# Gate products on the Strassen–Winograd path: weight sums built by accumulating DMA, products reordered, pacing rates and DMA scratch size adjusted

A Trainium2 kernel in Tile, reviewed for correctness before it was run.

## The reference

~~~python
import jax, jax.numpy as jnp
from jax import lax
import numpy as np
D_MODEL = 2048
BATCH = 1
SEQ = 256
DEPTH = 2
HEAD_DIM = 128
ROPE_THETA = 10000.0
BLOCK_Q = 128
EPS = 1e-6
NEG_INF = -1e30
A_HEADS = 8
A_KV_HEADS = 2
IDX_HEADS = 16
IDX_DIM = 128
IDX_TOPK = 256
CONV_CH = 1024
CONV_WIDTH = 31
C_HEADS = 8
N_BRANCH = 3
A_WIDTH = A_HEADS * HEAD_DIM
A_KV_WIDTH = A_KV_HEADS * HEAD_DIM
C_WIDTH = C_HEADS * HEAD_DIM
SPLITS = (A_WIDTH, A_KV_WIDTH, A_KV_WIDTH, A_WIDTH,
          IDX_HEADS * IDX_DIM, IDX_DIM, IDX_HEADS,
          2 * CONV_CH, CONV_CH,
          C_WIDTH, C_WIDTH, C_WIDTH, C_WIDTH,
          N_BRANCH * D_MODEL)
IN_WIDTH = sum(SPLITS)
kernel_name = "hybrid_dsa_conformer_stickbreak_block"
def rms_norm(x, w):
    xf = x.astype(jnp.float32)
    y = xf * lax.rsqrt(jnp.mean(xf * xf, axis=-1, keepdims=True) + EPS)
    return (y * w.astype(jnp.float32)).astype(x.dtype)
def layer_norm(x, w, b):
    xf = x.astype(jnp.float32)
    mu = jnp.mean(xf, axis=-1, keepdims=True)
    var = jnp.mean(jnp.square(xf - mu), axis=-1, keepdims=True)
    y = (xf - mu) * lax.rsqrt(var + EPS)
    return (y * w.astype(jnp.float32) + b.astype(jnp.float32)).astype(x.dtype)
def rope_tables(seq, dim):
    inv = 1.0 / (ROPE_THETA ** (jnp.arange(0, dim, 2, dtype=jnp.float32) / dim))
    ang = jnp.arange(seq, dtype=jnp.float32)[:, None] * inv[None, :]
    return jnp.cos(ang), jnp.sin(ang)
def apply_rope(x, cos, sin):
    half = x.shape[-1] // 2
    xf = x.astype(jnp.float32)
    x1, x2 = xf[..., :half], xf[..., half:]
    c, s = cos[None, :, None, :], sin[None, :, None, :]
    return jnp.concatenate([x1 * c - x2 * s, x2 * c + x1 * s], axis=-1).astype(x.dtype)
def split_points():
    return [int(o) for o in np.cumsum(np.array(SPLITS))[:-1]]
def dsa_attention(q, k, v, qi, ki, wi, top_k):
    b, s, h, dh = q.shape
    g = h // A_KV_HEADS
    gather = jax.vmap(lambda arr, ids: arr[ids])
    outs = []
    for start in range(0, s, BLOCK_Q):
        end = start + BLOCK_Q
        tq = start + jnp.arange(BLOCK_Q)
        causal = jnp.arange(end)[None, :] <= tq[:, None]
        rel = jnp.einsum('bthd,bsd->bhts', qi[:, start:end].astype(jnp.float32), ki[:, :end].astype(jnp.float32))
        score = jnp.einsum('bhts,bth->bts', jax.nn.relu(rel), wi[:, start:end].astype(jnp.float32))
        score = jnp.where(causal[None], score, NEG_INF)
        kk = min(top_k, end)
        _, idx = lax.top_k(score, kk)
        valid = idx <= tq[None, :, None]
        ks = gather(k, idx)
        vs = gather(v, idx)
        qb = q[:, start:end].reshape(b, BLOCK_Q, A_KV_HEADS, g, dh)
        logits = jnp.einsum('btcgd,btncd->btcgn', qb.astype(jnp.float32), ks.astype(jnp.float32)) * (dh ** -0.5)
        logits = jnp.where(valid[:, :, None, None, :], logits, NEG_INF)
        p = jax.nn.softmax(logits, axis=-1)
        o = jnp.einsum('btcgn,btncd->btcgd', p.astype(v.dtype), vs)
        outs.append(o.reshape(b, BLOCK_Q, h * dh))
    return jnp.concatenate(outs, axis=1)
def stick_breaking_attention(q, k, v):
    b, s, h, dh = q.shape
    outs = []
    for start in range(0, s, BLOCK_Q):
        end = start + BLOCK_Q
        tq = start + jnp.arange(BLOCK_Q)
        strict = (jnp.arange(end)[None, :] < tq[:, None])[None, None]
        z = jnp.einsum('bthd,bshd->bhts', q[:, start:end].astype(jnp.float32), k[:, :end].astype(jnp.float32)) * (dh ** -0.5)
        log_beta = jax.nn.log_sigmoid(z)
        log_keep = jnp.where(strict, jax.nn.log_sigmoid(-z), 0.0)
        after = lax.cumsum(log_keep, axis=3, reverse=True) - log_keep
        a = jnp.where(strict, jnp.exp(log_beta + after), 0.0)
        o = jnp.einsum('bhts,bshd->bthd', a.astype(v.dtype), v[:, :end])
        outs.append(o.reshape(b, BLOCK_Q, h * dh))
    return jnp.concatenate(outs, axis=1)
def conformer_conv(u, conv_w, conv_b, ln_w, ln_b):
    a, gt = jnp.split(u, 2, axis=-1)
    y = a * jax.nn.sigmoid(gt)
    y = lax.conv_general_dilated(y, conv_w.astype(y.dtype), window_strides=(1,),
                                 padding=[(CONV_WIDTH - 1, 0)],
                                 dimension_numbers=('NWC', 'WIO', 'NWC'),
                                 feature_group_count=CONV_CH) + conv_b
    y = layer_norm(y, ln_w, ln_b)
    return jax.nn.silu(y)
def hybrid_layer(x, norm_w, w_in, conv_w, conv_b, cln_w, cln_b, w_a_out, w_b_out, w_c_out, w_out, cos, sin, top_k):
    b, s, _ = x.shape
    h = rms_norm(x, norm_w)
    proj = h @ w_in
    (qa, ka, va, za, qi, ki, wi, ub, zb, qc, kc, vc, zc, gates) = jnp.split(proj, split_points(), axis=-1)
    qa = apply_rope(qa.reshape(b, s, A_HEADS, HEAD_DIM), cos, sin)
    ka = apply_rope(ka.reshape(b, s, A_KV_HEADS, HEAD_DIM), cos, sin)
    va = va.reshape(b, s, A_KV_HEADS, HEAD_DIM)
    qi = apply_rope(qi.reshape(b, s, IDX_HEADS, IDX_DIM), cos, sin)
    ki = apply_rope(ki.reshape(b, s, 1, IDX_DIM), cos, sin)[:, :, 0]
    wi = wi * (IDX_HEADS ** -0.5) * (IDX_DIM ** -0.5)
    y_a = (dsa_attention(qa, ka, va, qi, ki, wi, top_k) * jax.nn.silu(za)) @ w_a_out
    y_b = (conformer_conv(ub, conv_w, conv_b, cln_w, cln_b) * jax.nn.silu(zb)) @ w_b_out
    qc = qc.reshape(b, s, C_HEADS, HEAD_DIM)
    kc = kc.reshape(b, s, C_HEADS, HEAD_DIM)
    vc = vc.reshape(b, s, C_HEADS, HEAD_DIM)
    y_c = (stick_breaking_attention(qc, kc, vc) * jax.nn.silu(zc)) @ w_c_out
    g = jax.nn.sigmoid(gates).reshape(b, s, N_BRANCH, D_MODEL)
    merged = g[:, :, 0] * y_a + g[:, :, 1] * y_b + g[:, :, 2] * y_c
    return x + merged @ w_out
def setup_inputs(seed: int = 0) -> dict:
    key = jax.random.key(seed)
    ks = jax.random.split(key, 14)
    f32 = jnp.float32
    nrm = lambda k, shape, scale: jax.random.normal(k, shape, f32) * scale
    return {
        "x": nrm(ks[0], (BATCH, SEQ, D_MODEL), 1.0),
        "norm_w": 1.0 + nrm(ks[1], (DEPTH, D_MODEL), 0.02),
        "w_in": nrm(ks[2], (DEPTH, D_MODEL, IN_WIDTH), D_MODEL ** -0.5),
        "conv_w": nrm(ks[3], (DEPTH, CONV_WIDTH, 1, CONV_CH), CONV_WIDTH ** -0.5),
        "conv_b": nrm(ks[4], (DEPTH, CONV_CH), 0.01),
        "conv_ln_w": 1.0 + nrm(ks[5], (DEPTH, CONV_CH), 0.02),
        "conv_ln_b": nrm(ks[6], (DEPTH, CONV_CH), 0.01),
        "w_a_out": nrm(ks[7], (DEPTH, A_WIDTH, D_MODEL), A_WIDTH ** -0.5),
        "w_b_out": nrm(ks[8], (DEPTH, CONV_CH, D_MODEL), CONV_CH ** -0.5),
        "w_c_out": nrm(ks[9], (DEPTH, C_WIDTH, D_MODEL), C_WIDTH ** -0.5),
        "w_out": nrm(ks[10], (DEPTH, D_MODEL, D_MODEL), (2.0 * D_MODEL) ** -0.5),
        "final_norm_w": 1.0 + nrm(ks[11], (D_MODEL,), 0.02),
    }
def reference(x, norm_w, w_in, conv_w, conv_b, conv_ln_w, conv_ln_b, w_a_out, w_b_out, w_c_out, w_out, final_norm_w):
    seq = x.shape[1]
    top_k = min(IDX_TOPK, seq // 4)
    cos, sin = rope_tables(seq, HEAD_DIM)
    for i in range(DEPTH):
        x = hybrid_layer(x, norm_w[i], w_in[i], conv_w[i], conv_b[i], conv_ln_w[i], conv_ln_b[i],
                         w_a_out[i], w_b_out[i], w_c_out[i], w_out[i], cos, sin, top_k)
    return rms_norm(x, final_norm_w)
_drawn_inputs = setup_inputs
def setup_inputs(seed=0):
    import zlib
    import numpy as np
    out = dict(_drawn_inputs(seed))
    spreads = {}
    factors = {'norm_w': 4.499, 'conv_b': 8.0, 'conv_ln_w': 8.0, 'conv_ln_b': 8.0, 'final_norm_w': 2.91}
    for name, (base, spread) in spreads.items():
        noise = np.random.default_rng([zlib.crc32(name.encode()), seed]).standard_normal(out[name].shape)
        drawn = base * np.exp(spread * noise) if base else spread * noise
        out[name] = __import__('jax').numpy.asarray(drawn.astype(out[name].dtype))
    for name, factor in factors.items():
        out[name] = (out[name] * factor).astype(out[name].dtype)
    return out
~~~

## The kernel before

This version passed the check below.

Parts that the change does not touch are left out, as marked.

~~~python
from contextlib import ExitStack, nullcontext
from functools import partial
import concourse.bass as bass
import concourse.tile as tile
from concourse import mybir
from concourse._compat import with_exitstack
F32 = mybir.dt.float32
F32R = mybir.dt.float32r
U16 = mybir.dt.uint16
AF = mybir.ActivationFunctionType
ALU = mybir.AluOpType
AX = mybir.AxisListType
P = 128
S = 256
NT = S // P
D = 2048
KD = D // P
CW = 1024
KC = CW // P
DEPTH = 2
NH = 8
NIH = 16
TOPK = 64
TAPS = 31
PRE = 2
EV, EV2 = (3,), (5,)
URGENT = 10 ** 6
EPS = 1e-6
NEG = -1e30
TAKEN = -3e38
RATES = (1.2, 1.1, 2.1)
LEAD = 4
TURN = (8, 6)
FAST = ((0, 0), (0, 1))
SCALE = float(128 ** -0.5)
WI_SCALE = float(16 ** -0.5 * 128 ** -0.5)
O_QA, O_KA, O_VA, O_ZA = 0, 1024, 1280, 1536
O_QI, O_KI, O_WI = 2560, 4608, 4736
O_UA, O_UG, O_ZB = 4752, 5776, 6800
O_QC, O_KC, O_VC, O_ZC, O_G = 7824, 8848, 9872, 10896, 11920
P_CW, P_CB, P_LW, P_LB, P_END = 0, 248, 256, 264, 272
C_NW, C_ID, C_ONE, C_CB, C_SM, C_UP, C_MEAN, C_COS, C_SIN, C_PR = (
    0, 32, 160, 288, 544, 672, 800, 928, 1184, 1440)
C_END = C_PR + DEPTH * P_END
@with_exitstack
def trunk(ctx: ExitStack, tc: tile.TileContext, x, xt, w_in, w_a, w_b, w_c, w_out,
          fnw, consts, out):
    nc = tc.nc
    cp = ctx.enter_context(tc.tile_pool(name="consts", bufs=1))
    wp = ctx.enter_context(tc.tile_pool(name="weights", bufs=1))
    sp = ctx.enter_context(tc.tile_pool(name="slots", bufs=1))
    tp = ctx.enter_context(tc.tile_pool(name="temps", bufs=1))
    dp = ctx.enter_context(tc.tile_pool(name="scratch", bufs=1, space=bass.MemoryType.DRAM))
    ap = ctx.enter_context(tc.tile_pool(name="acc", bufs=2, space=bass.MemoryType.PSUM))
    mp = ctx.enter_context(tc.tile_pool(name="mm", bufs=2, space=bass.MemoryType.PSUM))
    cst = cp.tile([P, C_END], F32, name="cst")
    xin = x.rearrange("(t p) d -> p t d", p=P)
    first = [None]
    def queued():
        return tc.issue_after(first[0].ins) if first[0] is not None else nullcontext()
    idle = tp.tile([P, P], F32, tag="dg", bufs=1, name="idle")
    nc.vector.memset(idle, 0.0)
    eps = cp.tile([P, 1], F32, name="eps")
    nc.vector.memset(eps, EPS)
    ident = cst[:, C_ID:C_ID + P]
    upper = cst[:, C_UP:C_UP + P]
    ones = cst[:, C_ONE:C_ONE + P]
    mean_w = cst[:, C_MEAN:C_MEAN + P]
    upper_r, ones_r = (cp.tile([P, P], F32R, name=n) for n in ("upper_r", "ones_r"))
    def heads(a, n):
# ... lines 71 to 74 left out
    uid = [0]
    def nm(s):
        uid[0] += 1
        return f"{s}_{uid[0]}"
    def slot(dt=F32):
        return sp.tile([P, KC, S], dt, tag="s8", bufs=12, name=nm("s8"))
    def big():
        return [slot(), slot()]
    def at(b, k):
        return b[k // KC][:, k % KC, :]
    def parts(n, own=()):
        own = list(own)
# ... lines 87 to 91 left out
    def lo(b, k, n=1, ts=slice(0, S)):
        return part(b, 1, k, n, ts)
    def split_at(b, k, n, src, ts=slice(0, S)):
        split(hi(b, k, n, ts), lo(b, k, n, ts), src)
    def mm_tile():
        return mp.tile([P, 1024], F32, tag="mm", name=nm("mm"))
    def acc_tile():
        return ap.tile([P, 2, 512], F32, tag="acc", name=nm("acc"))
    def t4(dt=F32):
        return tp.tile([P, 1024], dt, tag="t4", bufs=6, name=nm("t4"))
    def ev():
        return tp.tile([P, 512], F32, tag="ev", bufs=3, name=nm("ev"))
    def small(w=16, bufs=8):
        return tp.tile([P, w], F32, tag=f"sm{w}", bufs=bufs, name=nm("sm"))
# ... lines 106 to 108 left out
    def advance(e):
        try:
            e[1] = count[0] + next(e[0])
        except StopIteration:
            (stages if e in stages else turns).remove(e)
    turns = []
    def background(mm):
        for e in turns + stages[:2]:
            if e[1] <= count[0]:
                with tc.issue_after(mm.ins):
                    advance(e)
                break
# ... lines 121 to 123 left out
    def words(slots):
        if slots:
            both = sp.tile([P, 4096], U16, tag="s8", bufs=12, name=nm("s8"))
            return both[:, :2048], both[:, 2048:]
        return tuple(tp.tile([P, 2048], U16, tag="t4", bufs=6, name=nm("t4")) for _ in range(2))
    def turn_in(src, dst, then=None, slots=True):
        own, cols = words(slots)
        rows = own.rearrange("p (t w d) -> p t w d", t=NT, w=2)
        s16 = src.bitcast(U16).rearrange("p t (d w) -> p t d w", w=2)
        with tc.high_priority():
            for i in range(2):
                nc.scalar.copy(rows[:, :, i, :], s16[:, :, :, i])
        def steps():
            yield TURN[0]
            for t in range(NT):
                nc.sync.dma_start(cols.rearrange("p (g t) -> p g t", g=8)[:, :, t * P:(t + 1) * P],
                                  own[:, t * 1024:(t + 1) * 1024], transpose=True)
            yield TURN[1]
            halves_ = cols.rearrange("p (w f t) -> p w f t", w=2, f=4)
            into = own.bitcast(F32).rearrange("p (f t) -> p f t", f=4) if dst is None else dst
            d16 = into.bitcast(U16).rearrange("p f (t w) -> p f t w", w=2)
            nc.vector.tensor_copy(d16[:, :, :, 1], halves_[:, 1])
            nc.scalar.copy(d16[:, :, :, 0], halves_[:, 0])
            if dst is None:
                then(into, cols.bitcast(F32).rearrange("p (f t) -> p f t", f=4))
            elif then is not None:
                then()
        turns.append([steps(), count[0] + 0])
        advance(turns[-1])
    def start(gen):
        stages.append([gen, 0])
    def finish():
        while stages:
            advance(stages[0])
    hold = [False]
    def drain(after):
        if hold[0]:
            return
        while waiting and waiting[0][0] <= 0:
            with tc.issue_after(after.ins):
                for f in waiting.pop(0)[1]:
                    f()
            break
        for it in waiting:
            it[0] -= 1
    def flush():
        while waiting:
            for f in waiting.pop(0)[1]:
                f()
    newest = [None]
    landed = [None]
    lows = [None]
    def paced(dst, src):
        mark, copy = small(3, 12), small(5, 4)
        with tc.high_priority():
            nc.scalar.copy(mark, landed[0][:, 0, 0:3])
        seen = nc.gpsimd.tensor_copy(copy[:, :3], mark)
        with tc.issue_after(seen.ins):
            nc.gpsimd.dma_start(dst, src)
    def operands(shape):
        return tuple(wp.tile(shape, F32R, tag=t, bufs=3, name=nm(t)) for t in ("wh", "wl"))
    def load_unit(w, k0, kn, segs, dst=None):
        n = sum(c for _, c in segs)
        raw = wp.tile([P, kn, n], F32, tag="raw", bufs=6, name=nm("raw"))
        if dst is None:
            dst = operands([P, kn, n])
        count[0] += 1
        with tc.high_priority():
            o = 0
            for c0, c in segs:
                src = w[k0 * P:(k0 + kn) * P, c0:c0 + c].rearrange("(k p) c -> p k c", p=P)
                if count[0] == 2:
                    nc.scalar.dma_start(raw[:, :, o:o + c], src)
                else:
                    with queued():
                        dma = nc.sync.dma_start(raw[:, :, o:o + c], src)
                    if count[0] <= 9:
                        first[0] = dma
                o += c
            if count[0] == 9:
                with queued():
                    first[0] = nc.sync.dma_start(cst[:, C_ID:], consts[:, C_ID:])
        return (raw, *dst)
    def high(u):
        with tc.high_priority():
            nc.scalar.copy(u[1], u[0])
        landed[0] = u[1].bitcast(F32)
    def low(u):
        with tc.high_priority():
            sub = nc.vector.tensor_sub(u[2], u[0], u[1].bitcast(F32))
        lows[0] = sub
        drain(sub)
    def unit(*args, **kw):
        u = load_unit(*args, **kw)
        high(u)
        low(u)
        return u[1:]
    def mult(o, lhsT, rhs, start, stop):
        newest[0] = nc.tensor.matmul(o, lhsT, rhs, start=start, stop=stop, skip_group_check=True)
        return newest[0]
    def chunk_T(w, c0, n, act, nk, t0=0):
        acc = acc_tile()
        nf = n // P
        nt = S - t0
        ku = min(8, 1024 // n)
        for k0 in range(0, nk, ku):
            wh, wl = unit(w, k0, ku, [(c0, n)])
            for k in range(ku):
                both = act[(k0 + k) // 4][:, (k0 + k) % 4, :, t0:]
                for f in range(nf):
                    mult(acc[:, f, :2 * nt].rearrange("p (w t) -> p w t", w=2), wh[:, k, f * P:(f + 1) * P],
                         both, k0 + k == 0, False)
            for k in range(ku):
                for f in range(nf):
                    mm = mult(acc[:, f, :nt], wl[:, k, f * P:(f + 1) * P], hi(act, k0 + k)[:, 0, t0:],
                              False, k0 + k == nk - 1)
            background(mm)
        return acc[:, :nf, :2 * nt]
    def total(acc, dst):
        with tc.high_priority():
            nt = acc.shape[2] // 2
            nc.scalar.copy(dst, acc[:, :, nt:])
            nc.vector.tensor_add(dst, acc[:, :, :nt], dst)
    def summed(acc):
        nf = acc.shape[1]
# ... lines 249 to 269 left out
    def token_products(accs, n, w_, act, k0, ku, nk, ts):
# ... lines 271 to 276 left out
        return mm
    def chunk_steps(w, segs, act, nk, ku=2):
        acc = acc_tile()
        n = sum(c for _, c in segs)
        accs = [acc[:, t, :] for t in range(NT)]
        for k0 in range(0, nk, ku):
            background(token_products(accs, n, unit(w, k0, ku, segs), act, k0, ku, nk, range(NT)))
            yield
        return accs
    def chunk_W(w, c0, act):
# ... lines 287 to 298 left out
    def rsqrt_mean(ssum, n, buf=None):
        w_ = ssum.shape[-1]
        if buf is None:
            buf = small(8)[:, :4 * w_]
        if not isinstance(buf, tuple):
            buf = tuple(buf[:, i * w_:(i + 1) * w_] for i in range(4))
        r, m, a, b = buf
        with tc.high_priority(offset=URGENT):
            nc.scalar.activation(r, ssum, AF.Sqrt, scale=1.0 / n, bias=eps)
            nc.vector.tensor_scalar(m, ssum, 1.0 / n, EPS, op0=ALU.mult, op1=ALU.add)
            nc.vector.reciprocal(r, r)
            nc.vector.tensor_mul(a, r, r)
            nc.vector.scalar_tensor_tensor(b, m, -0.5, a, op0=ALU.mult, op1=ALU.mult)
            nc.vector.scalar_tensor_tensor(r, b, 1.5, r, op0=ALU.add, op1=ALU.mult)
        return r
    def warm_sqrt():
        d = small(1, 2)
        tc.keep_in_program_order(nc.scalar.activation(d, eps, AF.Sqrt))
    def diag_cols(r):
        dg = tp.tile([P, S], F32, tag="dg", bufs=1, name=nm("dg"))
# ... lines 319 to 321 left out
        return dg
    def split(h, l, src):
        nc.scalar.copy(h, src)
        nc.vector.tensor_sub(l, src, h.bitcast(F32))
    def pair(n):
        return tuple(tp.tile([P, n], F32R, tag=t, bufs=2, name=nm(t)) for t in ("ph", "pl"))
    def rope(acc, dst):
        a, a3 = summed(acc)
        nh, nt = a3.shape[1:]
        sw = ev()[:, :nh * nt]
        with tc.high_priority():
            nc.scalar.copy(sw[0:64, :], a[64:128, :])
            nc.scalar.copy(sw[64:128, :], a[0:64, :])
            s3 = sw.rearrange("p (h t) -> p h t", h=nh)
            nc.vector.tensor_mul(dst, a3, cos2[:, :nh, S - nt:])
            nc.vector.tensor_mul(s3, s3, sin2[:, :nh, S - nt:])
            nc.vector.tensor_add(dst, dst, s3)
    def sigmoid_of(a):
        sg = ev()
        with tc.high_priority():
            nc.scalar.activation(sg, a, AF.Sigmoid)
        return sg.rearrange("p (h t) -> p h t", h=2)
    def gate(c0, o, b, w, hx, park=None, slots=True):
        def gated(k, z, v):
            nc.scalar.activation(v, z, AF.Sigmoid)
            nc.vector.tensor_mul(z, v, z)
            nc.vector.tensor_mul(z, z, o[:, k:k + 4, :])
            b.extend(parts(4))
            split_at(b, k, 4, z)
            if park is not None:
                for i in range(k, k + 4, 2):
                    nc.gpsimd.dma_start(park[:, i:i + 2], part(b, slice(0, 2), i, 2))
        for k in range(0, KC, 4):
            turn_in(chunk_W(w, c0 + k * P, hx), None, partial(gated, k), slots)
    def taps(yT, cv, pr, c0, q):
        d = TAPS - 1 - q
        last = d == 0
        o = cv[:, c0:c0 + 4, :] if last else t4().rearrange("p (c t) -> p c t", c=4)
        for i in range(4):
            c = c0 + i
            wq = pr[:, P_CW + c * TAPS + q:P_CW + c * TAPS + q + 1]
            if last:
                nc.scalar.activation(o[:, i, :], yT[:, c, :], AF.Identity, scale=wq,
                                     bias=pr[:, P_CB + c:P_CB + c + 1])
            else:
                nc.scalar.activation(o[:, i, :S - d], yT[:, c, :S - d], AF.Copy, scale=wq)
        if not last:
# ... lines 369 to 393 left out
    x1 = dp.tile([NT, P, D], F32, name="x1")
    parked = [dp.tile([P, KC, 2, S], F32R, name=f"parked{b}") for b in range(3)]
    gates = [dp.tile([NT, P, D], F32, name=f"gates{b}") for b in range(3)]
# ... lines 397 to 408 left out
    for layer in range(DEPTH):
# ... lines 410 to 414 left out
        rb = tp.tile([P, S], F32, tag="rb", bufs=1, name=nm("rb"))
# ... lines 416 to 565 left out
        for j in range(2):
# ... lines 567 to 580 left out
            for q in reversed(range(TAPS)):
                waiting.append([4, [partial(taps, yT, cv, pr, j * 4, q)]])
                if q % 4 == 0:
                    waiting.append([4, []])
        qcT = slot()
        for h in range(0, NH, 4):
# ... lines 587 to 681 left out
        def index(t, qiT=qiT, kiT=kiT, wi=wi, bias=bias):
            n = (t + 1) * P
            cb = cst[:, C_CB + S - n:C_CB + S]
            sc = tp.tile([P, S], F32, tag="sc", bufs=2, name=nm("sc"))
            bs = tp.tile([P, S], F32, tag="bias", bufs=2, name=nm("bias"))
            for g in range(NIH // 4):
                ps = mm_tile()
                for q in range(4):
                    hd = g * 4 + q
                    nc.tensor.matmul(ps[:, q * n:(q + 1) * n], at(qiT, hd)[:, t * P:(t + 1) * P],
                                     kiT[:, 0, :n], start=True, stop=True)
                rl = t4()
                nc.scalar.activation(rl[:, :4 * n], ps[:, :4 * n], AF.Relu)
                for q in range(4):
                    hd = g * 4 + q
                    nc.vector.scalar_tensor_tensor(sc[:, :n], rl[:, q * n:(q + 1) * n], wi[:, t, hd:hd + 1],
                                                   cb if hd == 0 else sc[:, :n], op0=ALU.mult, op1=ALU.add)
                yield 2
            for _ in range(TOPK // 8):
                m8 = small(8)
                nc.vector.max(m8, sc[:, :n])
                nc.vector.match_replace(sc[:, :n], m8, sc[:, :n], TAKEN)
            nc.vector.tensor_scalar(bs[:, :n], sc[:, :n], -2e38, NEG, op0=ALU.is_gt, op1=ALU.mult)
            nc.vector.tensor_tensor(bs[:, :n], bs[:, :n], cb, op=ALU.min)
            bias[t] = bs
        for t in range(NT):
            start(index(t))
        def early(b, j):
            a = chunk_N(w, [(O_G + b * D + j * 512, 512)], hx, KD)
            sg_ = t4().rearrange("p (t d) -> p t d", t=NT)
            with tc.high_priority():
                for t in range(NT):
                    nc.scalar.activation(sg_[:, t, :], a[t], AF.Sigmoid)
            nc.gpsimd.dma_start(gates[b][:, :, j * 512:(j + 1) * 512].rearrange("t p d -> p t d"), sg_)
        for j in range(0, 2):
            early(1, j)
        finish()
        def attend(t, c, qaT=qaT, kaT=kaT, va=va, bias=bias):
            n = (t + 1) * P
            ts_ = slice(t * P, (t + 1) * P)
            ps = mm_tile()
            for q in range(4):
                nc.tensor.matmul(ps[:, q * n:(q + 1) * n], qaT[:, c * 4 + q, ts_], kaT[:, c, :n],
                                 start=True, stop=True)
            lg = t4()
            l3 = lg[:, :4 * n].rearrange("p (h s) -> p h s", h=4)
            nc.vector.scalar_tensor_tensor(l3, ps[:, :4 * n].rearrange("p (h s) -> p h s", h=4), SCALE,
                                           heads(bias[t][:, :n], 4), op0=ALU.mult, op1=ALU.add)
            mx, sm = small(4), small(4)
            nc.vector.tensor_reduce(mx, l3, op=ALU.max, axis=AX.X, negate=True)
# ... lines 732 to 735 left out
            nc.vector.tensor_mul(l3, l3, sm.unsqueeze(2).to_broadcast([P, 4, n]))
            yield 5
            pst = mm_tile()
            for s in range(t + 1):
                for q in range(4):
                    nc.tensor.transpose(pst[:, s * 512 + q * P:s * 512 + (q + 1) * P],
                                        l3[:, q, s * P:(s + 1) * P], ident)
            ph, pl = pair(1024)
            split(ph[:, :4 * n], pl[:, :4 * n], pst[:, :4 * n])
            yield 3
            po = mm_tile()
            for s in range(t + 1):
                for i, (u, v) in enumerate(((va[0], ph), (va[0], pl), (va[1], ph))):
                    nc.tensor.matmul(po[:, :512], u[:, s, c * P:(c + 1) * P], v[:, s * 512:(s + 1) * 512],
                                     start=s == 0 and i == 0, stop=s == t and i == 2)
            nc.scalar.copy(qaT[:, c * 4:c * 4 + 4, ts_], po[:, :512].rearrange("p (h t) -> p h t", h=4))
        for t in range(NT):
            for c in range(2):
# ... lines 754 to 758 left out
        def conv_norm(cv=cv, pr=pr):
            work = t4()
            def fold(w_, first, second):
                w4 = w_.rearrange("p (c t) -> p c t", c=4)
                nc.vector.tensor_add(w4, first, second)
                nc.vector.tensor_add(w_[:, :512], w_[:, :512], w_[:, 512:])
                nc.vector.tensor_add(w_[:, :S], w_[:, :S], w_[:, S:2 * S])
                return w_[:, :S]
            s1 = fold(work, cv[:, :4, :], cv[:, 4:, :])
            yield 3
            ps = mm_tile()
            nc.tensor.matmul(ps[:, :S], mean_w, s1, start=True, stop=True)
            sq = [t4().rearrange("p (c t) -> p c t", c=4) for _ in range(2)]
            for i in range(2):
                cs = cv[:, i * 4:i * 4 + 4, :]
                nc.vector.tensor_sub(cs, cs, heads(ps[:, :S], 4))
                nc.scalar.activation(sq[i], cs, AF.Square)
            s2 = fold(work, *sq)
            yield 6
            vs = mm_tile()
            nc.tensor.matmul(vs[:, :S], mean_w, s2, start=True, stop=True)
            r = rsqrt_mean(vs[:, :S], 1, t4())
            for i in range(2):
                cs = cv[:, i * 4:i * 4 + 4, :]
                nc.vector.tensor_mul(cs, cs, heads(r, 4))
                sg = t4()
                for c in range(4):
                    cc = i * 4 + c
                    lw, lb = pr[:, P_LW + cc:P_LW + cc + 1], pr[:, P_LB + cc:P_LB + cc + 1]
                    nc.scalar.activation(sg[:, c * S:(c + 1) * S], cs[:, c, :], AF.Sigmoid, bias=lb, scale=lw)
                    nc.vector.tensor_scalar(cs[:, c, :], cs[:, c, :], lw, lb, op0=ALU.mult, op1=ALU.add)
                nc.vector.tensor_mul(cs, cs, sg.rearrange("p (c t) -> p c t", c=4))
        start(conv_norm())
        gate(O_ZC, qcT, [], w, hx, parked[2])
        gb = []
        finish()
        gate(O_ZB, cv, gb, w, hx, slots=False)
        fast = FAST
        mix = [slot(F32R).rearrange("p a b -> p (a b)").rearrange("p (k i t) -> p k i t", k=KC, i=2)
               for _ in range(4)]
        def mixtures():
            for h in range(2):
                f = []
                for u in range(2):
                    v = t4().rearrange("p (k t) -> p k t", k=4)
                    nc.vector.tensor_add(v, hx[2 * u + h][:, :, 0, :].bitcast(F32), hx[2 * u + h][:, :, 1, :].bitcast(F32))
                    f.append(v)
                (a11, a21), (a12, a22) = ((v[:, :, :P], v[:, :, P:]) for v in f)
                m1, m2 = (t4().rearrange("p (n k t) -> p n k t", n=2, k=4) for _ in range(2))
                yield 1
                for n, (o, x_, y_, op) in enumerate((
                        (m1[:, 0], a21, a22, ALU.subtract), (m1[:, 1], m1[:, 0], a11, ALU.subtract),
                        (m2[:, 0], a12, m1[:, 1], ALU.add), (m2[:, 1], a11, a21, ALU.subtract))):
                    nc.vector.tensor_tensor(o, x_, y_, op=op)
                    split(mix[n][:, 4 * h:4 * h + 4, 0, :], mix[n][:, 4 * h:4 * h + 4, 1, :], o)
                    yield 1
        start(mixtures())
        gate(O_ZA, qaT, [], w, hx, parked[0], slots=False)
        finish()
        mg = [v.rearrange("p a b -> p (a b)").rearrange("p (j t d) -> p j t d", j=2, t=NT) for v in big()]
        def turn(j, mg=mg):
            yield 1
            ps = mm_tile().rearrange("p (k t) -> p k t", t=S)
            for kk in range(4):
                for t in range(NT):
# ... lines 824 to 830 left out
        def unpark(b):
            g = parts(KC)
            back.extend(partial(paced, g[k // 4][:, k % 4], parked[b][:, k]) for k in range(KC))
            return g
        kind = [0]
        def combine(gate_of=None):
            gx = gb
            for n, b in enumerate((1, 2, 0)):
                if n == 1:
                    gx = unpark(b)
                if n == 2:
                    gx = ahead
                for j in range(4):
                    if n == 1 and j == 3:
                        ahead = unpark(0)
                    if b == 1 or (b, j // 2) in fast:
                        sg_ = t4().rearrange("p (t d) -> p t d", t=NT)
                        nc.gpsimd.dma_start(sg_, gates[b][:, :, j * 512:(j + 1) * 512].rearrange("t p d -> p t d"))
                        sg = [sg_[:, t, :] for t in range(NT)]
                    else:
                        kind[0] = 2
                        g = yield from chunk_steps(w, [(O_G + b * D + j * 512, 512)], hx, KD)
                        sg = [ev() for _ in range(NT)]
                        with tc.high_priority():
                            for t in range(NT):
                                nc.scalar.activation(sg[t], g[t], AF.Sigmoid)
                    kind[0] = min(n, 1)
                    y = yield from chunk_steps((w_a, w_b, w_c)[b][layer], [(j * 512, 512)], gx, KC)
                    with tc.high_priority():
                        for t in range(NT):
                            dst = mg[j // 2][:, j % 2, t, :]
                            if n == 0:
                                nc.vector.tensor_mul(dst, y[t], sg[t])
                            else:
                                nc.vector.tensor_mul(sg[t], y[t], sg[t])
                                nc.vector.tensor_add(dst, dst, sg[t])
                    if n == 2:
                        start(turn(j))
        def mixed(n):
            return lambda i, k: mix[n][:, k, i, :]
        def plain(t, k0):
            return lambda i, k: part(hx, i, k0 + k, 1, slice(t * P, (t + 1) * P))[:, 0, :]
        def product(o, act, u, w_):
            for n, (i, j) in enumerate(((0, 0), (1, 0), (0, 1))):
                for k in range(2):
                    mult(o, act(i, 2 * u + k), w_[j][:, k, :], u == 0 and n == 0 and k == 0, u == 3 and n == 2 and k == 1)
        def summands(a_, b_, op=ALU.add, dst=None):
            o = t4().rearrange("p (k c) -> p k c", k=2) if dst is None else dst
            with tc.high_priority(), tc.issue_after(lows[0].ins):
                nc.vector.tensor_tensor(o, a_, b_, op=op)
            return o
        def halves(src):
            u = (src, *operands([P, 2, 512]))
            high(u)
            low(u)
            return u[1:]
        def strassen(b, jj):
            c0 = O_G + b * D + jj * 1024
            kept = []
            pa, pb = mm_tile(), mm_tile()
            o1, o5, o6, o7 = pa[:, :512], pa[:, 512:], pb[:, :512], pb[:, 512:]
            for u in range(4):
                def block(k0, c):
                    return load_unit(w, k0 + 2 * u, 2, [(c0 + c, 512)], dst=(None, None))[0]
                b11, b12 = block(0, 0), block(0, 512)
                product(o1, plain(0, 0), u, halves(b11))
                s5 = summands(b11, b12)
                yield 1
                product(o5, mixed(0), u, halves(s5))
                yield 2
                b22 = block(KC, 512)
                s6 = tp.tile([P, 1024], F32, tag=("ph", "pl")[u % 2], bufs=2, name=nm("s6")).rearrange(
                    "p (k c) -> p k c", k=2)
                summands(s5, b22, dst=s6)
                kept.append(s6)
                product(o6, mixed(1), u, halves(s6))
                s7 = summands(b12, b22)
                yield 2
                product(o7, mixed(3), u, halves(s7))
                yield 2
            res = [t4().rearrange("p (t d) -> p t d", t=NT) for _ in range(2)]
            c11, c21, c12, c22 = (r[:, t, :] for r in res for t in range(NT))
            with tc.high_priority():
                nc.scalar.copy(c11, o1)
                nc.vector.tensor_add(c21, o6, c11)
                nc.vector.tensor_sub(c12, o5, c21)
                nc.vector.tensor_add(c21, o7, c21)
                nc.vector.tensor_sub(c22, o5, c21)
                nc.scalar.activation(c22, c22, AF.Sigmoid)
            yield 3
            pc, pd = mm_tile(), mm_tile()
            o2, o4, o3 = pc[:, :512], pc[:, 512:], pd[:, :512]
            for u in range(4):
                b21 = block(KC, 0)
                product(o2, plain(0, KC), u, halves(b21))
                s4 = summands(kept[u], b21, dst=kept[u])
                yield 1
                product(o4, plain(1, KC), u, halves(s4))
                yield 2
                product(o3, mixed(2), u, halves(block(KC, 512)))
                yield 1
            with tc.high_priority():
                nc.vector.tensor_add(c11, o2, c11)
                nc.vector.tensor_add(c21, o4, c21)
                nc.vector.tensor_add(c12, o3, c12)
                nc.scalar.activation(res[0], res[0], AF.Sigmoid)
                nc.scalar.activation(c12, c12, AF.Sigmoid)
            for q in range(2):
                j = jj * 2 + q
                back.extend(partial(paced, gates[b][t, :, j * 512:(j + 1) * 512], res[q][:, t, :])
                            for t in range(NT))
            yield 3
        plainly = combine()
        fast_ = [x_ for b, jj in fast for x_ in [strassen(b, jj)]]
        owed = -LEAD
        for _ in plainly:
            owed += RATES[kind[0]]
            if back:
                back.pop(0)()
            while owed >= 0 and fast_:
                try:
                    owed -= next(fast_[0])
                except StopIteration:
                    fast_.pop(0)
        last = layer == DEPTH - 1
        warm_sqrt()
        if last:
            ssq = small(10).rearrange("p (t j) -> p t j", t=NT)
            xf = [slot(), slot()]
            xfr = [v.rearrange("p a b -> p (a b)") for v in xf]
            fw = slot()
            fwr = fw.rearrange("p a b -> p (a b)")
            nc.sync.dma_start(fwr, fnw.partition_broadcast(P))
        else:
            ssq = small(8).rearrange("p (t j) -> p t j", t=NT)
            xn = (big(), parts(KD))
        nwn = cst[:, C_NW + (DEPTH - 1) * KD:C_NW + DEPTH * KD]
        def residual(c0, n):
            xc = t4()[:, :NT * n].rearrange("p (t d) -> p t d", t=NT)
            if layer == 0:
                nc.sync.dma_start(xc, xin[:, :, c0:c0 + n])
            else:
                nc.sync.dma_start(xc, x1[:, :, c0:c0 + n].rearrange("t p d -> p t d"))
            return xc
        def emit_x(xc, accs, q, c0, ts):
            n = xc.shape[-1]
            with tc.high_priority(offset=URGENT):
                for a_, t in zip(accs, ts):
                    nc.vector.tensor_add(xc[:, t, :], a_, xc[:, t, :])
            if last:
                sq = ev()
                for t in ts:
                    with tc.high_priority(offset=URGENT):
                        nc.scalar.activation(sq[:, :n], xc[:, t, :], AF.Square, accum_out=ssq[:, t, q:q + 1])
                    nc.vector.tensor_mul(xfr[t][:, c0:c0 + n], xc[:, t, :], fwr[:, c0:c0 + n])
            else:
                x_squares([xc[:, t, :] for t in ts], ssq, q, ts)
                if q < 3:
                    x_parts(x_turn(xc), xn, c0 // P, nwn, 4)
        def store_x(xc, c0):
            if not last:
                n = xc.shape[-1]
                nc.scalar.dma_start(x1[:, :, c0:c0 + n].rearrange("t p d -> p t d"), xc)
        for q in range(3 if last else 4):
            c0 = q * 512
            tail = residual(c0, 512)
# ... lines 997 to 1008 left out
        for k0 in range(0, KD, 4):
            ks = slice(k0 % KC, k0 % KC + 4)
            unit(w_out[layer], k0, 4, [(c0, n)], dst=(oh[k0 // KC][:, ks, :], ol[k0 // KC][:, ks, :]))
        for t in range(NT):
            acc = acc_tile()[:, 0, :]
            for k0 in range(0, KD, KC):
                token_products([acc], n, (oh[k0 // KC], ol[k0 // KC]), mx, k0, KC, KD, [t])
            emit_x(xc, [acc[:, :n]], 4, c0, [t])
            r = rsqrt_mean(ssq_total(ssq[:, t:t + 1, :]), D)
            for j in range(4):
                js = slice(j * 512, (j + 1) * 512)
                with tc.high_priority(offset=URGENT):
                    if j % 2:
                        nc.scalar.mul(xfr[t][:, js], xfr[t][:, js], r)
                    else:
                        nc.vector.tensor_scalar(xfr[t][:, js], xfr[t][:, js], r, None, op0=ALU.mult)
                    nc.sync.dma_start(out[t * P:(t + 1) * P, js], xfr[t][:, js])
def _constants(nw, params):
    import numpy as np
    c = np.zeros((P, C_END), np.float32)
    c[:, C_NW:C_ID] = nw.reshape(P, -1)
    c[:, C_PR:] = params.reshape(P, -1)
    i = np.arange(P)
    c[:, C_ID:C_ID + P] = np.eye(P, dtype=np.float32)
    c[:, C_CB + P:C_CB + S] = np.where(i[None, :] <= i[:, None], 0.0, NEG)
    c[:, C_SM:C_SM + P] = i[:, None] < i[None, :]
    c[:, C_UP:C_UP + P] = i[:, None] > i[None, :]
    c[:, C_ONE:C_ONE + P] = 1.0
    c[:, C_MEAN:C_MEAN + P] = 1.0 / CW
    inv = (1.0 / (np.float32(10000.0) ** (np.arange(0, P, 2, dtype=np.float32) / np.float32(P)))).astype(np.float32)
    ang = np.arange(S, dtype=np.float32)[None, :] * inv[:, None]
    cos, sin = np.cos(ang), np.sin(ang)
    c[:64, C_COS:C_COS + S], c[64:, C_COS:C_COS + S] = cos, cos
    c[:64, C_SIN:C_SIN + S], c[64:, C_SIN:C_SIN + S] = -sin, sin
    return c
def kernel(x, norm_w, w_in, conv_w, conv_b, conv_ln_w, conv_ln_b, w_a_out, w_b_out, w_c_out, w_out,
           final_norm_w):
    import concourse.bacc as _bacc
    import numpy as np
    from concourse.bass_utils import run_bass_kernel_spmd as _run
    def col(a, k):
        return np.asarray(a).reshape(DEPTH, k, P).transpose(2, 0, 1)
    cw = np.asarray(conv_w).reshape(DEPTH, TAPS, KC, P).transpose(3, 0, 2, 1).reshape(P, DEPTH, KC * TAPS)
    params = np.concatenate([cw, col(conv_b, KC), col(conv_ln_w, KC), col(conv_ln_b, KC)],
                            axis=2)
    ins = {
        "x": np.asarray(x).reshape(S, D), "xt": np.asarray(x).reshape(S, KD, P).transpose(2, 1, 0), "w_in": w_in, "w_a": w_a_out, "w_b": w_b_out, "w_c": w_c_out,
        "w_out": w_out, "fnw": final_norm_w, "consts": _constants(col(norm_w, KD), params),
    }
    nc = _bacc.Bacc("TRN2", target_bir_lowering=False, num_devices=1)
    arrays, args = {}, []
    for name, a in ins.items():
        a = np.ascontiguousarray(a)
        arrays[f"in_{name}_dram"] = a
        args.append(nc.dram_tensor(f"in_{name}_dram", a.shape, mybir.dt.from_np(a.dtype), kind="ExternalInput").ap())
    args.append(nc.dram_tensor("out_0_dram", (S, D), F32, kind="ExternalOutput").ap())
    with tile.TileContext(nc) as tc:
        trunk(tc, *args)
    r = _run(nc, [arrays], core_ids=[0])
    return r.results[0]["out_0_dram"].reshape(1, S, D)
~~~

## The change

The gate projections of branch 0 are computed with seven block products in place of eight. This version moves the weight-side sums off the vector engine: a block of `w_in` is loaded once, used, and turned into the next sum by a GpSimd DMA with `accum_op=ALU.add`. The products are reordered so that each sum is ready when its turn comes, with every product step costing one unit and `RATES` rescaled to match. Shrinking the dynamic DMA scratch to 4096 bytes makes room for the three new `cb` buffers.

~~~diff
--- before.py
+++ after.py
@@ -27,9 +27,9 @@
 URGENT = 10 ** 6
 EPS = 1e-6
 NEG = -1e30
 TAKEN = -3e38
-RATES = (1.2, 1.1, 2.1)
+RATES = (0.7, 0.7, 1.0)
 LEAD = 4
 TURN = (8, 6)
 FAST = ((0, 0), (0, 1))
 SCALE = float(128 ** -0.5)
@@ -181,11 +181,12 @@
         with tc.issue_after(seen.ins):
             nc.gpsimd.dma_start(dst, src)
     def operands(shape):
         return tuple(wp.tile(shape, F32R, tag=t, bufs=3, name=nm(t)) for t in ("wh", "wl"))
-    def load_unit(w, k0, kn, segs, dst=None):
+    def load_unit(w, k0, kn, segs, dst=None, raw=None):
         n = sum(c for _, c in segs)
-        raw = wp.tile([P, kn, n], F32, tag="raw", bufs=6, name=nm("raw"))
+        if raw is None:
+            raw = wp.tile([P, kn, n], F32, tag="raw", bufs=6, name=nm("raw"))
         if dst is None:
             dst = operands([P, kn, n])
         count[0] += 1
         with tc.high_priority():
@@ -873,74 +874,93 @@
         def product(o, act, u, w_):
             for n, (i, j) in enumerate(((0, 0), (1, 0), (0, 1))):
                 for k in range(2):
                     mult(o, act(i, 2 * u + k), w_[j][:, k, :], u == 0 and n == 0 and k == 0, u == 3 and n == 2 and k == 1)
-        def summands(a_, b_, op=ALU.add, dst=None):
-            o = t4().rearrange("p (k c) -> p k c", k=2) if dst is None else dst
-            with tc.high_priority(), tc.issue_after(lows[0].ins):
-                nc.vector.tensor_tensor(o, a_, b_, op=op)
-            return o
-        def halves(src):
-            u = (src, *operands([P, 2, 512]))
-            high(u)
-            low(u)
-            return u[1:]
+        def chained(src, k0, c):
+            sub = lows[0]
+            with tc.issue_after(sub.ins):
+                nc.gpsimd.dma_start(src, w[k0 * P:(k0 + 2) * P, c:c + 512].rearrange("(k p) c -> p k c", p=P),
+                                    accum_op=ALU.add)
         def strassen(b, jj):
             c0 = O_G + b * D + jj * 1024
-            kept = []
-            pa, pb = mm_tile(), mm_tile()
-            o1, o5, o6, o7 = pa[:, :512], pa[:, 512:], pb[:, :512], pb[:, 512:]
-            for u in range(4):
-                def block(k0, c):
-                    return load_unit(w, k0 + 2 * u, 2, [(c0 + c, 512)], dst=(None, None))[0]
-                b11, b12 = block(0, 0), block(0, 512)
-                product(o1, plain(0, 0), u, halves(b11))
-                s5 = summands(b11, b12)
-                yield 1
-                product(o5, mixed(0), u, halves(s5))
-                yield 2
-                b22 = block(KC, 512)
-                s6 = tp.tile([P, 1024], F32, tag=("ph", "pl")[u % 2], bufs=2, name=nm("s6")).rearrange(
-                    "p (k c) -> p k c", k=2)
-                summands(s5, b22, dst=s6)
-                kept.append(s6)
-                product(o6, mixed(1), u, halves(s6))
-                s7 = summands(b12, b22)
-                yield 2
-                product(o7, mixed(3), u, halves(s7))
-                yield 2
             res = [t4().rearrange("p (t d) -> p t d", t=NT) for _ in range(2)]
             c11, c21, c12, c22 = (r[:, t, :] for r in res for t in range(NT))
-            with tc.high_priority():
-                nc.scalar.copy(c11, o1)
-                nc.vector.tensor_add(c21, o6, c11)
-                nc.vector.tensor_sub(c12, o5, c21)
-                nc.vector.tensor_add(c21, o7, c21)
-                nc.vector.tensor_sub(c22, o5, c21)
-                nc.scalar.activation(c22, c22, AF.Sigmoid)
-            yield 3
-            pc, pd = mm_tile(), mm_tile()
-            o2, o4, o3 = pc[:, :512], pc[:, 512:], pd[:, :512]
+            def halves(src):
+                u = (src, *operands([P, 2, 512]))
+                high(u)
+                low(u)
+                return u[1:]
+            def fresh(k0, c, dst=None):
+                return load_unit(w, k0, 2, [(c0 + c, 512)], dst=(None, None), raw=dst)[0]
+            pa = mm_tile()
+            one = []
             for u in range(4):
-                b21 = block(KC, 0)
-                product(o2, plain(0, KC), u, halves(b21))
-                s4 = summands(kept[u], b21, dst=kept[u])
-                yield 1
-                product(o4, plain(1, KC), u, halves(s4))
-                yield 2
-                product(o3, mixed(2), u, halves(block(KC, 512)))
+                v = tp.tile([P, 1024], F32, tag=("ph", "pl")[u % 2], bufs=2, name=nm("ca")).rearrange(
+                    "p (k c) -> p k c", k=2)
+                one.append(fresh(2 * u, 0, v))
+                product(pa[:, :512], plain(0, 0), u, halves(v))
+                chained(v, 2 * u, c0 + 512)
                 yield 1
             with tc.high_priority():
-                nc.vector.tensor_add(c11, o2, c11)
-                nc.vector.tensor_add(c21, o4, c21)
-                nc.vector.tensor_add(c12, o3, c12)
-                nc.scalar.activation(res[0], res[0], AF.Sigmoid)
+                nc.scalar.copy(c11, pa[:, :512])
+                nc.scalar.copy(c21, pa[:, :512])
+            for u in range(4):
+                product(pa[:, 512:], plain(0, KC), u, halves(fresh(KC + 2 * u, 0)))
+                yield 1
+            with tc.high_priority():
+                nc.vector.tensor_add(c11, pa[:, 512:], c11)
+                nc.scalar.activation(c11, c11, AF.Sigmoid)
+            pb = mm_tile()
+            for u in range(4):
+                product(pb[:, :512], mixed(0), u, halves(one[u]))
+                chained(one[u], KC + 2 * u, c0 + 512)
+                yield 1
+            with tc.high_priority():
+                nc.scalar.copy(c12, pb[:, :512])
+                nc.scalar.copy(c22, pb[:, :512])
+            pc = mm_tile()
+            two = []
+            def first(u):
+                v = wp.tile([P, 2, 512], F32, tag="cb", bufs=3, name=nm("cb"))
+                two.append(fresh(KC + 2 * u, 512, v))
+                product(pc[:, :512], mixed(2), u, halves(v))
+                chained(v, 2 * u, c0 + 512)
+            def second(u):
+                product(pc[:, 512:], mixed(3), u, halves(two[u]))
+            for u in range(3):
+                first(u)
+                yield 1
+            second(0)
+            yield 1
+            for u in range(4):
+                product(pb[:, 512:], mixed(1), u, halves(one[u]))
+                chained(one[u], KC + 2 * u, c0)
+                yield 1
+            with tc.high_priority():
+                nc.vector.tensor_add(c21, pb[:, 512:], c21)
+                nc.vector.tensor_sub(c12, c12, c21)
+            first(3)
+            yield 1
+            for u in range(1, 4):
+                second(u)
+                yield 1
+            with tc.high_priority():
+                nc.vector.tensor_add(c12, pc[:, :512], c12)
                 nc.scalar.activation(c12, c12, AF.Sigmoid)
+                nc.vector.tensor_add(c21, pc[:, 512:], c21)
+                nc.vector.tensor_sub(c22, c22, c21)
+                nc.scalar.activation(c22, c22, AF.Sigmoid)
+            pd = mm_tile()
+            for u in range(4):
+                product(pd[:, :512], plain(1, KC), u, halves(one[u]))
+                yield 1
+            with tc.high_priority():
+                nc.vector.tensor_add(c21, pd[:, :512], c21)
+                nc.scalar.activation(c21, c21, AF.Sigmoid)
             for q in range(2):
                 j = jj * 2 + q
                 back.extend(partial(paced, gates[b][t, :, j * 512:(j + 1) * 512], res[q][:, t, :])
                             for t in range(NT))
-            yield 3
         plainly = combine()
         fast_ = [x_ for b, jj in fast for x_ in [strassen(b, jj)]]
         owed = -LEAD
         for _ in plainly:
@@ -1054,9 +1074,9 @@
     ins = {
         "x": np.asarray(x).reshape(S, D), "xt": np.asarray(x).reshape(S, KD, P).transpose(2, 1, 0), "w_in": w_in, "w_a": w_a_out, "w_b": w_b_out, "w_c": w_c_out,
         "w_out": w_out, "fnw": final_norm_w, "consts": _constants(col(norm_w, KD), params),
     }
-    nc = _bacc.Bacc("TRN2", target_bir_lowering=False, num_devices=1)
+    nc = _bacc.Bacc("TRN2", target_bir_lowering=False, num_devices=1, dynamic_dma_scratch_size=4096)
     arrays, args = {}, []
     for name, a in ins.items():
         a = np.ascontiguousarray(a)
         arrays[f"in_{name}_dram"] = a
~~~

## The check

The check is the build for the chip, then a run in the instruction-level simulator with its race detector on. The run must end, and the outputs must be finite and agree with the reference within bounds. The ways it can end:

A. it passes
B. a data race: two accesses to the same memory (SBUF, PSUM or DRAM) that nothing orders, a PSUM bank conflict among them
C. a semaphore race: a wait that different increments can meet, or an increment or clear that is not ordered with a wait and can change what the wait sees
D. deadlock or hang: instructions wait on each other for ever, whether the build finds the cycle, the simulator stops, or the run times out
E. NaN or inf turns up in an output or on the way
F. wrong values: finite, but they differ from the reference by more than the check allows
G. a read of memory that was never written or still holds another tile's data, or an access out of bounds
H. the build refuses the kernel: no space, an operand or instruction that the hardware rules do not allow, or a check of the builder such as low-precision accumulation
I. the chip stops the program with an error

## The review, before the run

**Algebra: safe.** `one[u]` goes B11, B11+B12, +B22, +B21. `two[u]` goes B22, B22+B12. With mix = A21−A22, A21−A22−A11, A12+A21−A22−A11 and A11−A21:
- c21 = o1+o6+o7+o4 reduces to A21·B11+A22·B21.
- c12 = o5−(o1+o6)+o3 reduces to A11·B12+A12·B22.
- c22 = o5−(o1+o6+o7) reduces to A21·B12+A22·B22.

The order of the updates to `c12`, `c21` and `c22` respects this.

**Accumulating DMAs: safe.** `chained` follows the `high` and `low` reads of the same tile. Tile sees the write after the load and after both reads, and the next `halves` read waits for it. The `issue_after` names a vector instruction while the DMA is on GpSimd, so it probably adds no edge, but correctness does not rest on it. FP32 accumulate without a cast on the GpSimd queue is allowed (the Trainium skill, "DMA: Bandwidth & Descriptors").

**PSUM: safe.** Each product owns one 512-column bank of an `mm` tile, with one start and one stop. `pa`, `pb`, `pc`, `pd` fit two slots: `pc` follows `pa`, and `pd` follows `pb`. A `turn` tile can take `pc`'s slot.

**SBUF slots: probably safe.** `cb` needs 3 × 4096 = 12288 bytes, which is what cutting the scratch from 16 KiB to 4 KiB frees. `two[3]` reuses `two[0]`, whose last read is in `second(0)`, traced earlier. Four `ca` tiles fill the two `ph` and two `pl` slots. A [128, 2, 512] DMA gives about 17 descriptors per engine, far below a 4 KiB ring.

**Names: safe.** The local `first(u)` shadows the outer `first` list only inside `strassen`. `queued` and `load_unit` still close over the list.

**Pacing: least trusted.** `gates[0]` is written only by `strassen`, through `back`, and is read by `combine` at n == 2. Nothing but trace order guarantees that the write comes first. Tile orders accesses as traced, so a read traced first gets the old bytes.

- Each generator now yields 28 units, so two cost 56. The `back.extend` is after the last yield, so the second generator must be resumed once more, with `owed >= 0` after 56 units.
- n = 0 gives 16 yields × 0.7 = 11.2.
- n = 1 gives 32 × 1.0 + 16 × 0.7 = 43.2.
- Less `LEAD`, that is 50.4 when n = 2 begins, so about 51 of 56 steps are traced.
- The first generator finishes in n = 1, j = 1, and its four stores drain in time for j = 0 and j = 1.
- j = 0 and j = 1 of n = 2 add 8 × 0.7 = 5.6, reaching 56.0 at the very last yield before j = 2.

Even if rounding lets the second generator end at that yield, `if back: back.pop(0)()` ran before the `while` loop. All four stores are therefore still queued. `combine` resumes and at once traces `nc.gpsimd.dma_start(sg_, gates[b][:, :, j * 512:(j + 1) * 512]...)` for j = 2. Columns 1024–1535 of `gates[0]` have no earlier writer in layer 0.

The old rates gave 104 before n = 2. The old second generator queued its stores at 101, which left time for all four to be traced before j = 2.

The DRAM scratch is unwritten there, so the simulator supplies NaN. It passes through `nc.vector.tensor_mul(sg[t], y[t], sg[t])` into `mg`, then `w_out` and the residual. The root cause is a read before the write, and it should surface as a non-finite value. If the DMA itself is refused as an uninitialised read, the letter is G. If the scratch happened to hold finite bytes, it is F.

**Chances:** A 7, B 4, C 1, D 6, E 47, F 8, G 20, H 6, I 1.

Forecast: E

## The result

The version produced NaN or inf.

~~~text
NonfiniteError: gates0_86 has 131072 nan elements, 100%
~~~

## The repair

A later version passed the same check. Against the failing version:

~~~diff
--- before.py
+++ after.py
@@ -22,19 +22,19 @@
 NIH = 16
 TOPK = 64
 TAPS = 31
 PRE = 2
 EV, EV2 = (3,), (5,)
 URGENT = 10 ** 6
 EPS = 1e-6
 NEG = -1e30
 TAKEN = -3e38
-RATES = (0.7, 0.7, 1.0)
+RATES = (0.8, 0.8, 1.15)
 LEAD = 4
 TURN = (8, 6)
 FAST = ((0, 0), (0, 1))
 SCALE = float(128 ** -0.5)
 WI_SCALE = float(16 ** -0.5 * 128 ** -0.5)
 O_QA, O_KA, O_VA, O_ZA = 0, 1024, 1280, 1536
 O_QI, O_KI, O_WI = 2560, 4608, 4736
 O_UA, O_UG, O_ZB = 4752, 5776, 6800
 O_QC, O_KC, O_VC, O_ZC, O_G = 7824, 8848, 9872, 10896, 11920
~~~

## Why

**What the message says.** The read `gates[b][:, :, j * 512:(j + 1) * 512]` covers NT × P × 512 = 2 × 128 × 512 = 131072 elements. "gates0_86 has 131072 nan elements, 100%" is therefore one whole 512-column gate chunk of `gates[0]`, with no element written. The full scratch would be 524288 elements.

**The producer and its cost.** With `FAST = ((0, 0), (0, 1))`, every chunk of `gates[0]` is written by `strassen`, through stores appended to `back`. Each generator yields 4 + 4 + 4 + 3 + 1 + 4 + 1 + 3 + 4 = 28 times at cost 1. `back.extend` stands after the last yield, so the second generator queues its stores only when it is resumed with 56 units spent.

**The budget under `RATES = (0.7, 0.7, 1.0)`.**
- n = 0: 16 × 0.7 = 11.2.
- n = 1: 32 × 1.0 + 16 × 0.7 = 43.2.
- Less `LEAD`, 50.4 is available when n = 2 begins.
- j = 0 and j = 1 of n = 2 add 8 × 0.7 = 5.6, which makes 56.0 at the last yield before j = 2.

**The order at that point.** In the driving loop, `back.pop(0)()` comes before `while owed >= 0 and fast_`. If rounding lets the generator finish at that yield, its four stores have just been queued and none is traced. If not, they are not even queued. In both cases `combine` resumes and traces its `nc.gpsimd.dma_start(sg_, ...)` for j = 2 first. Tile orders accesses to the same bytes as traced, so the read precedes the write.

**Which chunk and layer.** The first generator ends at the third product yield of n = 1, j = 1, and its stores go out over the next four yields, so chunks 0 and 1 are written in time. At j = 3 at least half of the chunk is already stored. A chunk that is wholly NaN is therefore j = 2 of layer 0.

**Why the version before passed.** Its generators cost 50 each, and the second queued its stores at 97 net units, before a final `yield 3`. The old rates reach 97.8 at the tenth yield of n = 1, j = 3. The new costs shrank the target from 97 to 56, a factor of 0.58. The gate rate, which accounts for most of the budget, went from 2.1 to 1.0, a factor of 0.48.

**The repair.** The only changed line is `RATES = (0.8, 0.8, 1.15)`.
- n = 0 gives 12.8, and the first three chunks of n = 1 give 37.2. Net of `LEAD` that is 46.0.
- The eight gate yields of j = 3 bring it to 55.2. The next two yields bring it to 56.0 and 56.8.
- `unpark(0)` put eight loads in `back` at the start of j = 3, and those eight yields drained them.
- The four stores are then traced one per yield, by the second yield of n = 2 at the latest. The j = 2 read comes after eight.

This puts the write before the read, so the check is not merely silenced. Nothing enforces that order, though. It still rests on rates, yield counts and the length of `back`.

**Unrelated lines.** `chained` with `accum_op=ALU.add`, the `cb` tiles, the reordered products and `dynamic_dma_scratch_size=4096` stay as they were in the version that passed.

**Not settled.** Rounding decides whether the stores were queued before or after the j = 2 read; the fault is the same either way.

## On a chip

Yes. The program itself loads the gate chunk before storing it, so in layer 0 a chip would use whatever that DRAM held, and in layer 1 the same order would read layer 0's gate values, which are finite and wrong (not run). This rests on the code; nothing shown says what unwritten HBM holds.

## The review in hindsight

The review was right in both cause and letter. The deciding step was to total the yields against `RATES` and then look inside the driving loop: "`if back: back.pop(0)()` ran before the `while` loop. All four stores are therefore still queued." That settled the near tie at 56.0 without needing the rounding, and it picked the j = 2 read, which the count of 131072 elements fits.

One detail went further than the run did. The review followed the NaN through `tensor_mul` into `mg`, `w_out` and the residual, but the tool named the scratch buffer `gates0_86` itself, so the check fired on that buffer's data rather than at a later stage.

The comparison with the old rates is correct but mixes bases: "104 before n = 2" and "101" are before `LEAD` is subtracted, while 50.4 and 56 are after it.

## What to carry to other kernels

When interleaved Python generators decide the order in which a scratch buffer's store and load are traced, count yields and rates up to the load, and count the queue between the end of the producer and the actual store. Look at the order of pop and advance inside one trip, since it can cost a whole trip. Redo the count whenever a step's cost, a rate or the place where stores are queued changes: here the target fell to 0.58 of its old value and the main rate to 0.48 of its own, and the load overtook the store. Tile keeps accesses to the same bytes in traced order; it does not move a load behind a store that is traced later.
